# A change to a kernel

A Trainium2 kernel in raw Bass. Each change is traced through the code before it is run; then its result is given, and at the end why.

## The inputs

From the reference program:

~~~python
D_MODEL = 1024
BATCH = 1
SEQ = 512
DEPTH = 2
CHUNK = 64
Q_BLOCK = 128
EPS = 1e-6
D_PLE = 256
D_FF = 2816
A_HEADS = 8
A_KV_HEADS = 2
A_HEAD_DIM = 64
A_WINDOW = 128
A_WINDOW_CHUNKS = A_WINDOW // CHUNK
S5_CH = 256
S5_GROUP = 16
S5_GROUPS = S5_CH // S5_GROUP
S5_STATE = 64
C_HEADS = 8
C_HEAD_DIM = 64
C_Q_RANK = 256
C_KV_RANK = 128
IDX_HEADS = 4
IDX_DIM = 64
TOPK_MAX = 256
D_HEADS = 4
D_HEAD_DIM = 64
EV_WIDTHS = (A_HEADS * A_HEAD_DIM, A_KV_HEADS * A_HEAD_DIM, A_KV_HEADS * A_HEAD_DIM, S5_CH)
EV_IN = A_HEADS * A_HEAD_DIM + 2 * A_KV_HEADS * A_HEAD_DIM + S5_CH
EV_OUT = A_HEADS * A_HEAD_DIM + S5_CH
OD_WIDTHS = (C_Q_RANK, C_KV_RANK, IDX_DIM, IDX_HEADS,
             2 * D_HEADS * D_HEAD_DIM, 2 * D_HEADS * D_HEAD_DIM, 2 * D_HEADS * D_HEAD_DIM)
OD_IN = C_Q_RANK + C_KV_RANK + IDX_DIM + IDX_HEADS + 6 * D_HEADS * D_HEAD_DIM
OD_OUT = C_HEADS * C_HEAD_DIM + 2 * D_HEADS * D_HEAD_DIM
kernel_name = 'hybrid_streaming_encoder'
~~~

The reference program's inputs, by name, type and shape:

~~~text
x: float32 [1, 512, 1024]
p: float32 [2, 1, 512, 256]
norms: float32 [2, 4, 1024]
ffn_w_gate: float32 [2, 2, 1024, 2816]
ffn_w_up: float32 [2, 2, 1024, 2816]
ffn_w_down: float32 [2, 2, 2816, 1024]
ple_w_gate: float32 [2, 1024, 1024]
ple_w_proj: float32 [2, 256, 1024]
ev_w_in: float32 [1, 1024, 1024]
ev_w_out: float32 [1, 768, 1024]
a_sinks: float32 [1, 8]
s5_lam_re: float32 [1, 16, 64]
s5_lam_im: float32 [1, 16, 64]
s5_log_dt: float32 [1, 16]
s5_b_re: float32 [1, 16, 64, 16]
s5_b_im: float32 [1, 16, 64, 16]
s5_c_re: float32 [1, 16, 16, 64]
s5_c_im: float32 [1, 16, 16, 64]
s5_d: float32 [1, 16, 16]
s5_w_glu: float32 [1, 256, 256]
od_w_in: float32 [1, 1024, 1988]
od_w_out: float32 [1, 1024, 1024]
c_q_norm: float32 [1, 256]
c_kv_norm: float32 [1, 128]
c_w_uq: float32 [1, 256, 512]
c_w_uk: float32 [1, 128, 8, 64]
c_w_uv: float32 [1, 128, 8, 64]
c_w_qidx: float32 [1, 256, 256]
d_lam_q1: float32 [1, 64]
d_lam_k1: float32 [1, 64]
d_lam_q2: float32 [1, 64]
d_lam_k2: float32 [1, 64]
d_head_norm: float32 [1, 128]
final_norm: float32 [1024]
~~~

## The kernel

This version passes the check below. Parts that the changes do not touch are left out, as marked.

~~~python
from contextlib import ExitStack
import math
import concourse.bass as bass
from concourse import mybir
F32 = mybir.dt.float32
F32R = mybir.dt.float32r
I32 = mybir.dt.int32
ACT = mybir.ActivationFunctionType
ALU = mybir.AluOpType
AX_X = mybir.AxisListType.X
MULT, ADD, SUB = ALU.mult, ALU.add, ALU.subtract
P = 128
D = 1024
T = 512
FF = 2816
KD = D // P
# ... lines 17 to 21 left out
GROUP = 4
QB = 128
NQ = T // QB
CH = 64
HD = 64
# ... lines 27 to 29 left out
LOWEST = -3e38
# ... lines 31 to 33 left out
NORMS = 9
# ... lines 35 to 44 left out
STARTS = tuple(sum(LENGTHS[:i]) for i in range(len(LENGTHS) + 1))
# ... lines 46 to 49 left out
IDX = 4
# ... lines 51 to 63 left out
def encoder(nc, A, out):
    with ExitStack() as ctx:
# ... lines 66 to 68 left out
        def sem(name):
            return ctx.enter_context(nc.semaphore(name))
# ... lines 71 to 78 left out
        t1, at_t1 = sb("t1", [P, 2, T])
        t2, at_t2 = sb("t2", [P, 2, T])
        square, at_square = sb("square", [P, 2, T])
        rstd, _ = sb("rstd", [P, T])
        std, at_std = sb("std", [P, T])
        sumsq, at_sumsq = sb("sumsq", [P, T])
        ident, _ = sb("ident", [P, P])
        ones, _ = sb("ones", [P, P])
        minus, _ = sb("minus", [P, 1])
        gains, _ = sb("gains", [P, NORMS, KD])
        eps, _ = sb("eps", [P, 1])
        s5_par, _ = sb("s5_par", [P, 3, S5_J])
        sc, _ = sb("sc", [P, 40, S5_J])
        stat, _ = sb("stat", [P, 8, 16])
# ... lines 93 to 152 left out
        kept = [over(f"kept{m}", [P, (m + 1) * QB], a)
# ... lines 154 to 175 left out
        result = over("result", [P, KD, T], free_lo)
        first_sq = over("first_sq", [P, KD, T], free_lo)
        ps = ctx.enter_context(nc.psum_tensor("ps", [P, 8, T], F32))
        scratch_u = nc.dram_tensor("scratch_u", [S5_G * S5_P, S5_L, S5_C], F32).ap()
        scratch_y = nc.dram_tensor("scratch_y", [S5_G * S5_P, S5_L, S5_C], F32).ap()
# ... lines 181 to 184 left out
        h_loaded = [sem(f"h_loaded{i}") for i in range(KD // 2)]
# ... lines 186 to 189 left out
        h_ready = sem("h_ready")
        x_hi_ready = sem("x_hi_ready")
        x_lo_ready = sem("x_lo_ready")
        sum_step = sem("sum_step")
# ... lines 194 to 198 left out
        z_ready = sem("z_ready")
        p_loaded = sem("p_loaded")
        p_hi_ready = sem("p_hi_ready")
        p_ready = sem("p_ready")
        ple_scaled = sem("ple_scaled")
        ple_gate = sem("ple_gate")
# ... lines 205 to 210 stand in the diff
        tab = sem("tab")
        tab_act = sem("tab_act")
        tab_pe = sem("tab_pe")
        tab_taps = sem("tab_taps")
        tab_zero = sem("tab_zero")
        tab_c = sem("tab_c")
# ... lines 217 to 225 left out
        ev = {n: sem(f"ev_{n}") for n in ("v_turned", "v_ready", "scores", "max", "bias", "exp",
                                          "sink_exp", "recip", "normed", "turned",
                                          "turned_copied", "pv", "hi", "lo")}
        od_s = {n: sem(f"od_{n}") for n in (
            "w_loaded", "sq_step", "ssq", "std", "rstd", "latent", "prep", "prep_read", "lam",
            "index_step", "sel_step", "const", "scores", "masked", "bias", "exp",
# ... lines 232 to 236 left out
        def turn_of(first, j, i=0):
            return i + (first + j) // SLOTS
        def split_hi(act, first, j, i=0):
# ... lines 240 to 245 left out
            act.activation(w_hi[:, slot], raw[:, slot], ACT.Copy).then_inc(hi_ready, 1)
        def split_lo(dve, first, j, i=0):
# ... lines 248 to 250 left out
            dve.wait_ge(hi_ready, i * 4 + (first + j + 1))
            dve.tensor_tensor(w_lo[:, slot], raw[:, slot], w_hi[:, slot].bitcast(F32), SUB)\
               .then_inc(split_ready, 1)
        def z_base(n):
            return 0 if n == 1 else EV_IN
# ... lines 256 to 261 stand in the diff
            dve.wait_ge(x_hi_ready, KD * n + k + 1)
            if n == 0:
                dve.wait_ge(h_loaded[k // 2], 16)
            dve.scalar_tensor_tensor(out=x_lo[:, k], in0=h[:, k], scalar=gains[:, n, k:k + 1],
                                     in1=x_hi[:, k].bitcast(F32), op0=MULT, op1=SUB)\
               .then_inc(x_lo_ready, 1)
        def reciprocal_root(dve, n):
            dve.wait_ge(std_ready, n + 1)
            dve.reciprocal(rstd[:], std[:]).then_inc(rstd_ready, 1)
            dve.wait_ge(rstd_ready, n + 1)
        def ffn_up_dve(dve, f, n, first):
            s = ffn_sems[f]
            def gate(i, b):
                dve.wait_ge(chunk_used, i * 4 + (first + 2 * b + 1))
                dve.tensor_tensor(t1[:, b], ps[:, 2 * b], rstd[:], MULT).then_inc(s["gate_scaled"], 1)
            def up(i, b):
                dve.wait_ge(chunk_used, i * 4 + (first + 2 * b + 2))
                dve.tensor_tensor(t2[:, b], ps[:, 2 * b + 1], rstd[:], MULT)\
# ... lines 280 to 282 left out
                dve.tensor_tensor(t2[:, b], t2[:, b], t1[:, b], MULT).then_inc(s["prod_done"], 1)
            def low(i, b):
                dve.wait_ge(s["act_hi_ready"], i * 2 + (b + 1))
                span = bass.ds((i * 2 + b) * T, T)
                dve.tensor_tensor(act_lo[:, span], t2[:, b], act_hi[:, span].bitcast(F32), SUB)\
                   .then_inc(s["act_ready"], 1)
            def two_tiles(i, peeled=False):
                split_lo(dve, first, AHEAD, i)
                split_lo(dve, first, AHEAD + 1, i)
                if peeled:
                    reciprocal_root(dve, n)
# ... lines 294 to 304 left out
        def down_dve(dve, n, first, steps, q, scale, after=None, beside=()):
            def update(k):
                group, d = divmod(k, GROUP)
                if d < GROUP - 1:
# ... lines 309 to 311 left out
                dve.scalar_tensor_tensor(out=h[:, k], in0=ps[:, (4, 0)[group] + d], scalar=scale,
                                         in1=h[:, k], op0=MULT, op1=ADD).then_inc(h_ready, 1)
            def low(k):
                if n < NORMS - 1:
# ... lines 316 to 325 left out
            for j in range(steps):
                split_lo(dve, first, AHEAD + steps + j)
                if j < GROUP:
# ... lines 329 to 331 left out
                elif j - GROUP < len(beside):
                    beside[j - GROUP](dve)
                if after and j == AFTER:
                    after(dve)
            for k in range(min(steps, GROUP), KD):
                update(k)
                low(k - 1)
            low(KD - 1)
# ... lines 340 to 346 stand in the diff
                   .then_inc(ple_term, 1)
                dve.wait_ge(ple_term, KD * layer + k + 1)
                dve.tensor_tensor(h[:, k], h[:, k], t2[:, k % 2], ADD).then_inc(h_ready, 1)
            for j, what in enumerate(PLE_ORDER):
                if what != "G1":
                    split_lo(dve, first, AHEAD + j)
                if what[0] == "G":
                    k = int(what[1])
                    if k == 0:
                        split_lo(dve, first, AHEAD + j + 1)
                        reciprocal_root(dve, n)
# ... lines 358 to 363 stand in the diff
                        gained_lo(dve, n + 1, 0)
                    finish(k)
            if n + 1 < NORMS - 1:
                for k in range(1, KD):
                    gained_lo(dve, n + 1, k)
        def scale_tile(dve, n, first, j, bank, dsts):
            dve.wait_ge(chunk_used, first + j + 1)
            for dst, rows in dsts:
                last = dve.tensor_tensor(dst, ps[rows, bank], rstd[rows], MULT)
            last.then_inc(z_ready, 1)
        def ev_in_dve(dve, n, first):
            everything = slice(0, P)
            dsts = [u_ch[:, 0], u_ch[:, 1], k_pad[:, CH:], v_pad[:, CH:]] + [zq[:, i] for i in range(4)]
            for j in range(EV_IN):
                if j != 1:
                    split_lo(dve, first, AHEAD + j)
                if j == 0:
                    split_lo(dve, first, AHEAD + 1)
                    reciprocal_root(dve, n)
# ... lines 383 to 403 left out
        def cmul(do, temps, o_re, o_im, a_re, a_im, b_re_, b_im_, shape, sign=1):
# ... lines 405 to 415 left out
            if sign < 0:
                do(a, a, b, ADD)
                do(o_im, a, minus[:, 0:1].unsqueeze(2).to_broadcast(shape), MULT)
            else:
                do(o_im, a, b, ADD)
        def dve_cmul(dve, *args):
            cmul(lambda o, a, b, op: tab_do(dve, dve.tensor_tensor(o, a, b, op)), (m_a, m_b), *args)
        def s5_exp(do, dve, dst, src, n):
            k, r, a = row(K_, n), row(RES, n), row(ACC, n)
            do(dve.tensor_scalar(k, src, 1.0 / math.log(2.0), ROUND, MULT, ADD))
            do(dve.tensor_scalar(k, k, ROUND, None, SUB))
            do(dve.tensor_scalar(k, k, -126.0, 127.0, ALU.max, ALU.min))
            do(dve.scalar_tensor_tensor(out=r, in0=k, scalar=-LN2[0], in1=src, op0=MULT, op1=ADD))
            do(dve.scalar_tensor_tensor(out=r, in0=k, scalar=-LN2[1], in1=r, op0=MULT, op1=ADD))
            do(dve.tensor_scalar(a, r, 1.0 / 5040, 1.0 / 720, MULT, ADD))
            for c in (1.0 / 120, 1.0 / 24, 1.0 / 6, 0.5, 1.0, 1.0):
                do(dve.tensor_tensor(a, a, r, MULT))
                do(dve.tensor_scalar(a, a, c, None, ADD))
# ... lines 434 to 527 left out
        def ev_dve(dve):
# ... lines 529 to 533 left out
            def biggest(m):
# ... lines 535 to 542 left out
                dve.tensor_tensor(stat[:, 6 + m % 2, 0:HEADS], stat[:, m % 2, 0:HEADS], sc[:, SINKS],
                                  ADD).then_inc(ev["bias"], 1)
# ... lines 545 to 582 left out
            dve.tensor_tensor(s_im[:, :, 1:], rot[2][:], rot[3][:], ADD).then_inc(s5["state_ready"], 1)
# ... lines 584 to 594 left out
            for t in range(S5_T):
                dve.scalar_tensor_tensor(
# ... lines 597 to 600 left out
                    op0=MULT, op1=ADD).then_inc(s5["skip_done"], 1)
# ... lines 602 to 609 left out
        def od_in_dve(dve, n, first):
            half, whole = slice(0, HD), slice(0, P)
            for j in range(OD_IN):
# ... lines 613 to 621 left out
                elif j == 3:
                    rows = slice(HD, HD + IDX)
# ... lines 624 to 627 left out
                if j == 8:
                    dve.wait_ge(od_s["std"], 2)
                    for i in range(2):
                        dve.reciprocal(sm[3 + i][:], sm[3 + i][:]).then_inc(od_s["rstd"], 1)
                    dve.wait_ge(od_s["rstd"], 2)
# ... lines 633 to 636 left out
        def od_dve(dve):
# ... lines 638 to 642 left out
            dve.tensor_reduce(sc[:, LAM, 0:2], lam_prod[:], AX_X, ADD).then_inc(od_s["lam"], 1)
            dve.wait_ge(od_s["lam"], 3)
            dve.scalar_tensor_tensor(out=sc[:, LAM, 2:3], in0=sc[:, LAM, 1:2], scalar=-LAM_INIT,
                                     in1=sc[:, LAM, 0:1], op0=ADD, op1=SUB).then_inc(od_s["lam"], 1)
# ... lines 647 to 650 left out
            for b, m in enumerate(CHOOSING):
                keys = (m + 1) * QB
                for i in range(IDX):
# ... lines 654 to 657 left out
                    dve.scalar_tensor_tensor(
                        out=kept[b][:], in0=sm[i][:, 0:keys], scalar=weight,
                        in1=kept[b][:] if i else causal[:, T - keys:], op0=MULT, op1=ADD).then_inc(od_s["index_step"], 1)
# ... lines 661 to 692 left out
            def mask(u):
                kind, m, hh = UNITS[u]
                keys = (m + 1) * QB
                for s in JOBS_OF[u]:
# ... lines 697 to 701 left out
                    dve.tensor_tensor_reduce(
                        out=sm[s % len(sm)][:, 0:keys], in0=ps[:, s % 3, 0:keys], in1=added,
                        scale=1.0, scalar=LOWEST, op0=ADD, op1=ALU.max,
                        accum_out=job[:, 0, s:s + 1]).then_inc(od_s["masked"], 1)
                for s in JOBS_OF[u]:
                    dve.wait_ge(od_s["masked"], s + 1)
                    dve.tensor_scalar(job[:, 1, s:s + 1], job[:, 0, s:s + 1], -SCALE, None, MULT)\
                       .then_inc(od_s["bias"], 1)
            def recip(u):
                for s in JOBS_OF[u]:
                    dve.wait_ge(od_s["exp"], s + 1)
                    dve.reciprocal(job[:, 3, s:s + 1], job[:, 2, s:s + 1]).then_inc(od_s["recip"], 1)
            def combine(u):
                if UNITS[u][0] != "d":
                    return
                keys = (UNITS[u][1] + 1) * QB
# ... lines 718 to 722 left out
                dve.scalar_tensor_tensor(out=one, in0=two, scalar=job[:, 3, t:t + 1], in1=one,
                                         op0=MULT, op1=ADD).then_inc(od_s["normed"], 1)
            def out_lo(m):
                dve.wait_ge(od_s["c_hi"], m + 1)
                span = [a[:, 0:4 * T].rearrange("p (i t) -> p i t", i=4)[:, :, m * QB:(m + 1) * QB]
# ... lines 728 to 736 left out
            for u in range(len(UNITS)):
# ... lines 738 to 748 left out
                if u == NORM_AT + 6:
                    dve.wait_ge(od_s["d_std"], 1)
                    dve.reciprocal(stat[:, 5], stat[:, 4]).then_inc(od_s["d_rstd"], 1)
# ... lines 752 to 757 left out
                if u - NORM_AT - 10 in range(4):
                    i = u - NORM_AT - 10
                    dve.wait_ge(od_s["d_hi"], i + 1)
                    span = slice((4 + i) * T, (5 + i) * T)
                    dve.tensor_tensor(act_lo[:, span], od[:, i], act_hi[:, span].bitcast(F32), SUB)\
                       .then_inc(od_s["d_lo"], 1)
            out_lo(NQ - 1)
        @block.vector
        def _(dve):
            dve.wait_ge(gains_loaded, 16)
            split_lo(dve, 0, 0)
            for k in range(KD):
# ... lines 770 to 778 left out
            ffn_up_dve(dve, 1, 2, STARTS[3])
            down_dve(dve, 3, STARTS[3] + FFN_UP, NF // 2, 2, 0.5, lambda v: embedding_lo(v, 0))
            ple_dve(dve, 0, 3, STARTS[4])
            ffn_up_dve(dve, 2, 4, STARTS[5])
            down_dve(dve, 5, STARTS[5] + FFN_UP, NF // 2, 3, 0.5)
            od_dve(dve)
# ... lines 785 to 795 stand in the diff
            for slot in range(SLOTS):
                sp.dma_start(raw[:, slot], A["weights"][slot]).then_inc(raw_loaded[slot], 16)
                if slot == 0:
                    sp.wait_ge(h_loaded[1], 16)
            sp.dma_start(s5_par[:], A["s5_par"]).then_inc(s5_loaded, 16)
            sp.dma_start(params[:], A["params"]).then_inc(param_loaded, 16)
            sp.dma_start(sc[:, SINKS], A["sinks"]).then_inc(param_loaded, 16)
            turns = CHUNKS // SLOTS
            with sp.Fori(1, turns, 1) as i:
                for slot in range(SLOTS):
                    sp.wait_ge(split_ready, i * SLOTS + (slot - SLOTS + 1))
                    sp.dma_start(raw[:, slot], A["weights"][bass.ds(i * SLOTS + slot, 1)]
                                 .rearrange("a p b f -> (a p) b f")).then_inc(raw_loaded[slot], 16)
            for c in range(turns * SLOTS, CHUNKS):
# ... lines 810 to 818 stand in the diff
            if n == 0:
                for k in range(1, KD):
                    pool.wait_ge(first_squared, k + 1)
                    if k > 1:
                        pool.wait_ge(sum_step, k - 1)
# ... lines 824 to 830 stand in the diff
                    pool.tensor_tensor(sumsq[:], h[:, 0], h[:, 0], MULT).then_inc(sum_step, 1)
                    done += 1
                    continue
                pool.tensor_tensor(square[:, k % 2], h[:, k], h[:, k], MULT).then_inc(sum_step, 1)
                pool.wait_ge(sum_step, done + 1)
                pool.tensor_tensor(sumsq[:], sumsq[:], square[:, k % 2], ADD).then_inc(sum_step, 1)
                done += 2
                pool.wait_ge(sum_step, done)
# ... lines 839 to 842 left out
        def s5_outputs_pool(pool):
# ... lines 844 to 853 left out
            do(c0_im[:], c0_im[:], minus[:, 0:1].unsqueeze(2).to_broadcast(FULL), MULT)
            TAB["outputs"] = steps[0]
        def ev_pool(pool):
# ... lines 857 to 868 left out
            for m in range(NQ):
                pool.wait_ge(ev["recip"], m + 1)
                pool.tensor_tensor(prob[:, m % 2], prob[:, m % 2],
                                   stat[:, 4 + m % 2, 0:HEADS].unsqueeze(2)
                                   .to_broadcast([P, HEADS, P]), MULT).then_inc(ev["normed"], 1)
        def load_embedding(pool, layer, segment):
            pool.wait_ge(chunk_used, STARTS[segment + 1] - NF // 2 + 3)
            pool.dma_start(p_raw[:], A["pT"][layer].rearrange("(k p) t -> p k t", p=P))\
                .then_inc(p_loaded, 16)
        def od_pool(pool):
# ... lines 879 to 891 left out
            pool.tensor_tensor(sm[0][:], sm[0][:], sm[1][:], ADD).then_inc(od_s["sq_step"], 1)
            for u, (kind, m, hh) in enumerate(UNITS):
                s = JOBS_OF[u][0]
                keys = (m + 1) * QB
# ... lines 896 to 898 left out
                if u - NORM_AT in range(4):
                    i = u - NORM_AT
                    pool.wait_ge(od_s["d_copied"], NQ)
                    pool.tensor_tensor(sq_d[:, i], od[:, i], od[:, i], MULT)\
                        .then_inc(od_s["d_sq"], 1)
                if u - NORM_AT - 7 in range(4):
                    i = u - NORM_AT - 7
                    pool.wait_ge(od_s["d_rstd"], 1)
                    blocks = [P, NQ, QB]
                    pool.tensor_tensor(sq_d[:, i].rearrange("p (m q) -> p m q", m=NQ),
                                       ident[:].unsqueeze(1).to_broadcast(blocks),
                                       stat[:, 5, NQ * i:NQ * i + NQ].unsqueeze(2)
                                       .to_broadcast(blocks), MULT).then_inc(od_s["d_diag"], 1)
        @block.gpsimd
        def _(pool):
            pool.memset(eps[:], EPS).then_inc(const_ready, 1)
            pool.memset(ones[:], 1.0).then_inc(const_ready, 1)
            pool.memset(minus[:], -1.0).then_inc(const_ready, 1)
            pool.memset(ident[:], 0.0).then_inc(const_ready, 1)
            pool.wait_ge(const_ready, 4)
            pool.affine_select(out=ident[:], in_=ident[:], compare_op=ALU.not_equal, fill=1.0,
# ... lines 920 to 927 left out
            load_embedding(pool, 0, 3)
            sum_squares(pool, 3)
            sum_squares(pool, 4)
            sum_squares(pool, 5)
            od_pool(pool)
            sum_squares(pool, 6)
# ... lines 934 to 939 stand in the diff
                           scale=1.0 / D).then_inc(std_ready, 1)
        def gained_hi(act, n, k):
            if n == 0:
                act.wait_ge(h_loaded[k // 2], 16)
            else:
                act.wait_ge(h_ready, tiles_before(n, k))
            act.activation(x_hi[:, k], h[:, k], ACT.Copy, scale=gains[:, n, k:k + 1])\
               .then_inc(x_hi_ready, 1)
        def ffn_up_act(act, f, n, first, split=True):
            s = ffn_sems[f]
            def silu(tile, b):
                act.wait_ge(s["gate_scaled"], tile + 1)
                act.activation(t1[:, b], t1[:, b], ACT.Silu).then_inc(s["silu_done"], 1)
            def product_hi(tile, b):
                act.wait_ge(s["prod_done"], tile + 1)
                act.activation(act_hi[:, bass.ds(tile * T, T)], t2[:, b], ACT.Copy)\
                   .then_inc(s["act_hi_ready"], 1)
            def two_tiles(i, peeled=False):
# ... lines 958 to 960 left out
                if peeled:
                    root(act, n)
# ... lines 963 to 971 left out
        def down_act(act, n, first, steps, after=None, at=AFTER):
# ... lines 973 to 981 left out
            for j in range(steps):
                split_hi(act, first, AHEAD + steps + j)
                if j < GROUP and n < NORMS - 1:
                    gained_hi(act, n, j)
                if after and j == at:
                    after(act)
            if n < NORMS - 1:
                for k in range(min(steps, GROUP), KD):
                    gained_hi(act, n, k)
# ... lines 991 to 997 stand in the diff
                if what[0] == "G":
                    k = int(what[1])
                    if k == 0:
                        split_hi(act, first, AHEAD + j + 1)
                        root(act, n)
# ... lines 1003 to 1008 stand in the diff
                for k in range(1, KD):
                    gained_hi(act, n + 1, k)
        def s5_turned_act(act):
            for half in range(4):
                act.wait_ge(tab_pe, half + 1)
                dst = (w_re, w_im)[half // 2]
                act.activation(dst[:, 4 * (half % 2):4 * (half % 2) + 4],
                               ps[:, 4 + half].rearrange("p (j q) -> p j q", j=4), ACT.Copy)\
                   .then_inc(tab_act, 1)
        def s5_taps_act(act):
            act.wait_ge(tab_pe, 5)
            act.activation(taps[:], ps[0:S5_P, 4:8].rearrange("p b (g x) -> p (b g) x", g=4),
                           ACT.Copy).then_inc(tab_taps, 1)
# ... lines 1022 to 1027 left out
        def ev_in_act(act, n, first):
            for j in range(EV_IN):
                if j != 1:
                    split_hi(act, first, AHEAD + j)
                if j == 0:
                    split_hi(act, first, AHEAD + 1)
                    root(act, n)
                if j in (2, 3):
                    act.wait_ge(z_ready, j - 1)
                    act.activation(u_sc[:, j - 2],
                                   u_ch[:, j - 2].rearrange("p (c s) -> p s c", s=S5_L), ACT.Copy)\
# ... lines 1039 to 1049 left out
        def ev_act(act):
            def exps(m):
                act.wait_ge(ev["bias"], m + 1)
                if m >= 2:
                    act.wait_ge(ev["turned"], m - 1)
                for hh in range(HEADS):
                    act.activation(prob[:, m % 2, hh],
                                   ps[:, 2 * (m % 2) + hh // 4, (hh % 4) * P:(hh % 4 + 1) * P],
                                   ACT.Exp, bias=stat[:, m % 2, hh:hh + 1], scale=SCALE,
                                   accum_out=stat[:, 2 + m % 2, hh:hh + 1]).then_inc(ev["exp"], 1)
                act.activation(stat[:, 6 + m % 2, 0:HEADS], stat[:, 6 + m % 2, 0:HEADS], ACT.Exp)\
                   .then_inc(ev["sink_exp"], 1)
            def turned(m):
# ... lines 1063 to 1065 left out
                act.activation(prob_t[:, m % 2], ps[:, 4:6].rearrange("p b (h q) -> p (b h) q", h=4),
                               ACT.Copy).then_inc(ev["turned_copied"], 1)
            def out_hi(m):
                act.wait_ge(ev["pv"], m + 1)
                act.activation(act_hi[:, 0:4 * T].rearrange("p (i t) -> p i t", i=4)
                               [:, :, m * QB:(m + 1) * QB],
                               ps[:, 6].rearrange("p (i q) -> p i q", i=4), ACT.Copy)\
# ... lines 1073 to 1076 left out
            act.activation(v_band[:], ps[:, 4:6].rearrange("p b (n x) -> p (b n) x", n=4), ACT.Copy)\
# ... lines 1078 to 1084 left out
            rows = scratch_y.rearrange("(j two p) s c -> two (p s) j c", two=2, p=S5_P)
# ... lines 1086 to 1102 left out
            for t in range(S5_T):
# ... lines 1104 to 1106 left out
                act.activation(glu[:, t], ps[:, t], ACT.Sigmoid).then_inc(s5["gate_ready"], 1)
# ... lines 1108 to 1111 left out
        def block_out(act, kind, m):
# ... lines 1113 to 1118 left out
            else:
                act.activation(act_hi[:, 0:4 * T].rearrange("p (i t) -> p i t", i=4)
                               [:, :, m * QB:(m + 1) * QB], src, ACT.Copy).then_inc(od_s["c_hi"], 1)
        def od_act(act):
            first = STARTS[6]
            for j in range(OD_IN):
# ... lines 1125 to 1129 left out
                if j == 7:
                    act.wait_ge(od_s["ssq"], 2)
                    for i, width in enumerate((2 * P, P)):
                        act.activation(sm[3 + i][:], ps[:, 5 + i], ACT.Sqrt, bias=eps[:, 0:1],
                                       scale=1.0 / width).then_inc(od_s["std"], 1)
            act.wait_ge(od_s["lam"], 2)
            act.activation(sc[:, LAM, 0:2], sc[:, LAM, 0:2], ACT.Exp).then_inc(od_s["lam"], 1)
            for number, (kind, i, bank) in enumerate(PREP):
                act.wait_ge(od_s["prep"], number + 1)
                if kind == "weight":
                    last = act.activation(stat[:, 6, 0:NQ * IDX], ps[:, bank, 0:NQ * IDX], ACT.Copy,
                                          scale=IDX ** -0.5)
                elif kind == "index":
# ... lines 1143 to 1145 left out
                    last = act.activation(sm[i % IDX][:, 0:keys], ps[:, bank, 0:keys], ACT.Relu,
                                          scale=HD ** -0.5)
                else:
                    dst = {"q_idx": q_idx, "q": q_t, "k": k_t, "v": v_h, "dv": v_d}[kind]
                    last = act.activation(dst[:, i], ps[:, bank], ACT.Copy)
                last.then_inc(od_s["prep_read"], 1)
            def exps(u):
                keys = (UNITS[u][1] + 1) * QB
                for s in JOBS_OF[u]:
                    act.wait_ge(od_s["bias"], s + 1)
                    buf = sm[s % len(sm)][:, 0:keys]
                    act.activation(buf, buf, ACT.Exp, bias=job[:, 1, s:s + 1], scale=SCALE,
                                   accum_out=job[:, 2, s:s + 1]).then_inc(od_s["exp"], 1)
            def turned(u):
                keys = (UNITS[u][1] + 1) * QB
# ... lines 1161 to 1163 left out
                act.activation(pt[:, u % 2, 0:keys], ps[:, 3 + u % 2, 0:keys], ACT.Copy)\
# ... lines 1165 to 1167 left out
            for u, (kind, m, hh) in enumerate(UNITS):
# ... lines 1169 to 1173 left out
                if u == NORM_AT + 6:
                    act.wait_ge(od_s["d_ssq"], 4)
                    act.activation(stat[:, 4], ps[:, 7, 0:16], ACT.Sqrt, bias=eps[:, 0:1],
                                   scale=1.0 / P).then_inc(od_s["d_std"], 1)
                if u - NORM_AT - 9 in range(4):
                    i = u - NORM_AT - 9
                    act.wait_ge(od_s["d_out"], i + 1)
                    act.activation(act_hi[:, (4 + i) * T:(5 + i) * T], od[:, i], ACT.Copy)\
                       .then_inc(od_s["d_hi"], 1)
            block_out(act, "c", NQ - 1)
        @block.scalar
        def _(act):
            x_rows = A["xT"].rearrange("(k p) t -> p k t", p=P)
            for i in range(KD // 2):
# ... lines 1188 to 1192 left out
            for k in range(1, KD):
# ... lines 1194 to 1196 left out
            for k in range(KD):
                act.activation(first_sq[:, k], h[:, k], ACT.Square).then_inc(first_squared, 1)
# ... lines 1199 to 1211 left out
            ffn_up_act(act, 1, 2, STARTS[3])
            down_act(act, 3, STARTS[3] + FFN_UP, NF // 2, lambda a: embedding_hi(a, 0))
            ple_act(act, 0, 3, STARTS[4])
            ffn_up_act(act, 2, 4, STARTS[5])
            down_act(act, 5, STARTS[5] + FFN_UP, NF // 2)
            od_act(act)
# ... lines 1218 to 1225 stand in the diff
            if n:
                pe.wait_ge(h_ready, tiles_before(n, GROUP))
            for k in range(KD):
                if n is not None:
                    pe.wait_ge(x_lo_ready, KD * n + k + 1)
                for part, (w, x) in enumerate(((w_hi, rhs[0]), (w_hi, rhs[1]), (w_lo, rhs[0]))):
                    last = pe.matmul(ps[:, bank], w[:, slot, k], x[:, k],
                                     start=(k == 0 and part == 0), stop=(k == KD - 1 and part == 2))
            last.then_inc(chunk_used, 1)
        def down_chunk(pe, first, j, group, start, stop_, rhs_hi, rhs_lo, i=0, whole=True):
            slot = slot_of(first, j)
            pe.wait_ge(split_ready, i * 4 + (first + j + 1))
            for d in range(GROUP):
                for row in range(2):
                    b = row * GROUP + d
# ... lines 1241 to 1244 left out
                if stop_ and d < GROUP - 1 and whole:
                    last.then_inc(tile_done, 1)
            last.then_inc(chunk_used, 1)
        def squares(pe, n):
            pe.wait_ge(sum_step, sums_before(n + 1))
            pe.matmul(ps[:, 3 if n in (3, 7) else 4], ones[:], sumsq[:], start=True, stop=True)\
              .then_inc(ssq_ready, 1)
        def ffn_up_pe(pe, f, n, first):
            s = ffn_sems[f]
            for j in range(4):
                in_chunk(pe, first, j, j, n=n if j == 0 else None)
                if j == (2 if n == 0 else 1):
                    squares(pe, n)
# ... lines 1258 to 1294 left out
        def ple_pe(pe, layer, n, first):
            for j, what in enumerate(PLE_ORDER):
                k = int(what[1])
                if what[0] == "P":
                    if k == 0:
                        pe.wait_ge(p_ready, layer + 1)
                        pe.wait_ge(h_ready, tiles_before(n, GROUP - 1))
                    else:
                        pe.wait_ge(ple_term, KD * layer + GROUP)
# ... lines 1304 to 1316 left out
                if k >= GROUP:
                    pe.wait_ge(ple_scaled, KD * layer + k - GROUP + 1)
# ... lines 1319 to 1321 left out
        def z_pe(pe, n, first, tiles, extra=None):
# ... lines 1323 to 1341 left out
        def s5_taps_pe(pe):
            pe.wait_ge(tab_c, TAB["outputs"])
            pe.wait_ge(tab_act, 5)
            for g in range(S5_G):
                j, rows = g // 2, slice(S5_N * (g % 2), S5_N * (g % 2) + S5_N)
# ... lines 1347 to 1355 left out
        def ev_pe(pe):
            def scores(m):
                if m >= 2:
                    pe.wait_ge(ev["exp"], HEADS * (m - 1))
                for kv in range(2):
                    rows = slice(HD * kv, HD * kv + HD)
# ... lines 1362 to 1380 left out
            def values(m):
# ... lines 1382 to 1384 left out
                for half in range(2):
                    cols = slice(CH * half, CH * half + CH)
                    for kv in range(2):
                        rows = slice(HD * kv, HD * kv + HD)
# ... lines 1389 to 1396 left out
            for part, w in enumerate((w_re, w_im)):
                for g in range(S5_G):
                    j, rows = g // 2, slice(S5_N * (g % 2), S5_N * (g % 2) + S5_N)
# ... lines 1400 to 1415 left out
            for g in range(S5_G):
                j, rows = g // 2, slice(S5_N * (g % 2), S5_N * (g % 2) + S5_N)
# ... lines 1418 to 1433 left out
        def gates_pe(pe):
            pe.wait_ge(tab_in, 80)
            pe.wait_ge(s5["gelu_done"], 1)
            pe.wait_ge(ev["exp"], HEADS * NQ)
# ... lines 1438 to 1442 left out
        def od_norms_pe(pe, j):
            if j == 6:
                pe.wait_ge(od_s["sq_step"], 4)
                pe.matmul(ps[:, 5], ones[:], sm[0][:], start=True, stop=True).then_inc(od_s["ssq"], 1)
                pe.matmul(ps[:, 6], ones[:], sm[2][:], start=True, stop=True).then_inc(od_s["ssq"], 1)
        def od_pe(pe):
# ... lines 1449 to 1452 left out
            for number, (kind, i, bank) in enumerate(PREP):
# ... lines 1454 to 1461 left out
                elif kind == "weight":
                    rows = slice(HD, HD + IDX)
# ... lines 1464 to 1466 left out
                elif kind == "index":
                    m, head = divmod(i, IDX)
                    rows = slice(HD * (head % 2), HD * (head % 2) + HD)
# ... lines 1470 to 1484 left out
            def scores(u):
                kind, m, hh = UNITS[u]
                queries, keys = slice(m * QB, (m + 1) * QB), (m + 1) * QB
                for n, s in enumerate(JOBS_OF[u]):
                    if s >= 3:
                        pe.wait_ge(od_s["masked"], s - 2)
                    half = n if kind == "d" else hh % 2
                    rows = slice(HD * half, HD * half + HD)
# ... lines 1493 to 1498 left out
            def turn(u):
# ... lines 1500 to 1507 left out
                for kb in range(m + 1):
                    last = pe.transpose(ps[:, 3 + u % 2, kb * QB:(kb + 1) * QB],
                                        sm[s % len(sm)][:, kb * QB:(kb + 1) * QB], ident[:])
                last.then_inc(od_s["turned"], 1)
            def values(u):
                kind, m, hh = UNITS[u]
                pe.wait_ge(od_s["turned_copied"], u + 1)
                if hh == 0:
                    if kind == "d" and m >= 2:
                        pe.wait_ge(od_s["d_copied"], m - 1)
                    if kind == "c" and m < 2:
                        pe.wait_ge(od_s["d_copied"], NQ - 1 + m)
                    if kind == "c" and m >= 2:
                        pe.wait_ge(od_s["c_lo"], m - 1)
                for kb in range(m + 1):
                    if kind == "d":
                        dst = ps[:, 5 + m % 2, hh * QB:(hh + 1) * QB]
                        lhs = v_d[:, kb, hh * P:(hh + 1) * P]
                    else:
                        rows = slice(HD * (hh % 2), HD * (hh % 2) + HD)
                        dst = ps[rows, 5 + m % 2, (hh // 2) * QB:(hh // 2 + 1) * QB]
                        lhs = v_h[:, kb, hh * HD:(hh + 1) * HD]
                    last = pe.matmul(dst, lhs, pt[:, u % 2, kb * QB:(kb + 1) * QB],
# ... lines 1531 to 1535 left out
            for u in range(len(UNITS)):
# ... lines 1537 to 1541 left out
                if u - NORM_AT - 2 in range(4):
                    i = u - NORM_AT - 2
                    pe.wait_ge(od_s["d_sq"], i + 1)
                    for b in range(NQ):
                        last = pe.matmul(ps[:, 7, NQ * i + b:NQ * i + b + 1],
                                         sq_d[:, i, b * QB:(b + 1) * QB], ones[:, 0:1],
                                         start=True, stop=True)
                    last.then_inc(od_s["d_ssq"], 1)
                if u - NORM_AT - 8 in range(4):
# ... lines 1551 to 1554 left out
                    pe.matmul(ps[:, 7], ones[:], sq_d[:, i], start=True, stop=True)\
# ... lines 1556 to 1558 left out
        def _(pe):
# ... lines 1560 to 1562 left out
            def ev_ready(pe, m):
                if m == 0:
                    pe.wait_ge(ev["lo"], NQ)
# ... lines 1566 to 1574 left out
            od_pe(pe)
            def od_ready(pe, m):
                if m == 0:
                    pe.wait_ge(od_s["c_lo"], NQ)
                if m == 2:
                    pe.wait_ge(od_s["d_lo"], 4)
# ... lines 1581 to 1588 stand in the diff
def _row_pairs(np, w):
    k, m = w.shape
    a = w.reshape(k // (2 * P), 2, P, m // (GROUP * P), GROUP, P).transpose(3, 0, 2, 1, 4, 5)
    return a.reshape(-1, P, BLOCKS, P)
def _heads(np, w, axis):
    order = [i + 4 * kv for i in range(4) for kv in range(2)]
# ... lines 1595 to 1597 left out
def layout(np, x):
# ... lines 1599 to 1601 left out
        both = np.stack([gate, up], 1).reshape(-1, P, BLOCKS, P)
# ... lines 1603 to 1613 left out
    od = np.concatenate([od[:, :452], np.zeros((D, 60), od.dtype), od[:, 452:]], 1)
# ... lines 1615 to 1629 left out
    gains = np.concatenate([g["norms"].reshape(8, D), g["final_norm"][None]], 0)
    arrays = {
        "xT": g["x"][0].T, "pT": g["p"][:, 0].transpose(0, 2, 1), "weights": weights,
        "gains": gains.reshape(NORMS, KD, P).transpose(2, 0, 1),
# ... lines 1634 to 1646 left out
def kernel(**inputs):
# ... lines 1648 to 1654 left out
    out = nc.dram_tensor("out", (D, T), F32, kind="ExternalOutput").ap()
    encoder(nc, A, out)
    r = run_bass_kernel_spmd(nc, [{"in_" + k: v for k, v in arrays.items()}], core_ids=[0])
    return np.ascontiguousarray(r.results[0]["out"].T).reshape(1, T, D)
~~~

## The check

Each version is built for the chip and then run in the instruction-level simulator with its race detector on. The run must end, and the outputs must be finite and agree with the reference within bounds. A version can fail by a data race, a semaphore race, a deadlock, NaN or inf, wrong values, a read of memory that it has not written, or a refusal by the build. The simulator fills memory that was never written with NaN and refuses most reads of bytes that still belong to an earlier tile. The race detector takes semaphore waits and drains, with what follows from them, as order. Queue order serves between TensorE's matmuls and transposes, except in the row-tile case below; on another engine it does not order a compute instruction's write after an earlier compute instruction's read, whatever the distance. It also counts as data races, when nothing orders them, two engines on one PSUM bank and 32-partition quadrant, reads included; two matmuls from different row tiles of one tiling mode into one bank and quadrant; and two Pool instructions in which different Q7 cores both read or both write the same 16 partitions, the cores being counted from each operand's start partition. A wait on an engine's compute instruction covers its earlier compute instructions. Most reads of SBUF or PSUM bytes last written under another tensor's name are refused, padding included.

## Change 1, to the kernel above

~~~diff
--- before.py
+++ after.py
@@ -205,6 +205,8 @@
         ple_term = sem("ple_term")
         stored = sem("stored")
         out_ready = sem("out_ready")
+        end = {n: sem(f"end_{n}") for n in ("square", "sums", "std", "rstd", "diag", "spread",
+                                            "copied", "gained", "out")}
         ffn_sems = [{n: sem(f"ffn{i}_{n}") for n in (
             "gate_scaled", "silu_done", "up_scaled", "prod_done", "act_hi_ready", "act_ready")}
             for i in range(4)]
@@ -256,6 +258,7 @@
         def tiles_before(n, k):
             return KD * (n - 1) + k + 1
         AFTER = 8
+        POOL_OUT = 2
         def sums_before(n):
             return 0 if n == 0 else KD - 1 + (2 * KD - 1) * (n - 1)
         def gained_lo(dve, n, k):
@@ -340,7 +343,16 @@
         def embedding_lo(dve, layer):
             dve.wait_ge(p_hi_ready, layer + 1)
             dve.tensor_tensor(p_lo[:], p_raw[:], p_hi[:].bitcast(F32), SUB).then_inc(p_ready, 1)
-        def ple_dve(dve, layer, n, first):
+        def ple_dve(dve, layer, n, first, last=False):
+            def finish_halves(k):
+                for half in range(2):
+                    cols = slice(half * T // 2, (half + 1) * T // 2)
+                    dve.wait_ge(ple_gate, KD * layer + k + 1 + half)
+                    dve.tensor_tensor(t2[:, k % 2, cols], ps[:, 4 + k % GROUP, cols],
+                                      t1[:, k % 2, cols], MULT).then_inc(ple_term, 1)
+                    dve.wait_ge(ple_term, KD * layer + k + 1 + half)
+                    dve.tensor_tensor(h[:, k, cols], h[:, k, cols], t2[:, k % 2, cols], ADD)\
+                       .then_inc(h_ready, 1)
             def finish(k):
                 dve.wait_ge(ple_gate, KD * layer + k + 1)
                 dve.tensor_tensor(t2[:, k % 2], ps[:, 4 + k % GROUP], t1[:, k % 2], MULT)\
@@ -358,6 +370,13 @@
                     dve.wait_ge(chunk_used, first + j + 1)
                     if k >= GROUP:
                         dve.wait_ge(chunk_used, first + PLE_ORDER.index("P1") + 1)
+                    if last and k == KD - 1:
+                        for half in range(2):
+                            cols = slice(half * T // 2, (half + 1) * T // 2)
+                            dve.tensor_tensor(t1[:, k % 2, cols], ps[:, k % GROUP, cols],
+                                              rstd[:, cols], MULT).then_inc(ple_scaled, 1)
+                        finish_halves(k)
+                        continue
                     dve.tensor_tensor(t1[:, k % 2], ps[:, k % GROUP], rstd[:], MULT)\
                        .then_inc(ple_scaled, 1)
                     if k == KD - 1 and n + 1 < NORMS - 1:
@@ -785,11 +804,19 @@
             down_dve(dve, 6, STARTS[7], OD_OUT // 2, 4, 1.0)
             ffn_up_dve(dve, 3, 6, STARTS[8])
             down_dve(dve, 7, STARTS[8] + FFN_UP, NF // 2, 5, 0.5, lambda v: embedding_lo(v, 1))
-            ple_dve(dve, 1, 7, STARTS[9])
-            reciprocal_root(dve, 8)
-            for k in range(KD):
+            ple_dve(dve, 1, 7, STARTS[9], last=True)
+            dve.wait_ge(end["std"], 1)
+            dve.reciprocal(stat[:, 5, 0:NQ], stat[:, 4, 0:NQ]).then_inc(end["rstd"], 1)
+            dve.wait_ge(end["rstd"], 1)
+            blocks = [P, NQ, QB]
+            dve.tensor_tensor(t1[:, 0].rearrange("p (m q) -> p m q", m=NQ),
+                              ident[:].unsqueeze(1).to_broadcast(blocks),
+                              stat[:, 5, 0:NQ].unsqueeze(2).to_broadcast(blocks), MULT)\
+               .then_inc(end["diag"], 1)
+            dve.wait_ge(end["spread"], 1)
+            for k in range(POOL_OUT, KD):
                 dve.scalar_tensor_tensor(out=result[:, k], in0=h[:, k], scalar=gains[:, 8, k:k + 1],
-                                         in1=rstd[:], op0=MULT, op1=MULT).then_inc(out_ready, 1)
+                                         in1=ps[:, 1], op0=MULT, op1=MULT).then_inc(out_ready, 1)
         @block.sync
         def _(sp):
             sp.dma_start(gains[:], A["gains"]).then_inc(gains_loaded, 16)
@@ -810,9 +837,11 @@
                 sp.wait_ge(split_ready, c - SLOTS + 1)
                 sp.dma_start(raw[:, c % SLOTS], A["weights"][c]).then_inc(raw_loaded[c % SLOTS], 16)
             rows = out.rearrange("(k p) t -> p k t", p=P)
-            for k in range(0, KD, 2):
-                sp.wait_ge(out_ready, k + 2)
+            for k in range(POOL_OUT, KD, 2):
+                sp.wait_ge(out_ready, k + 2 - POOL_OUT)
                 sp.dma_start(rows[:, k:k + 2], result[:, k:k + 2]).then_inc(stored, 16)
+            sp.wait_ge(end["out"], POOL_OUT)
+            sp.dma_start(rows[:, 0:POOL_OUT], result[:, 0:POOL_OUT]).then_inc(stored, 16)
             sp.wait_ge(stored, 16 * KD // 2)
         def sum_squares(pool, n):
             done = sums_before(n)
@@ -824,7 +853,7 @@
                     pool.tensor_tensor(sumsq[:], first_sq[:, 0] if k == 1 else sumsq[:],
                                        first_sq[:, k], ADD).then_inc(sum_step, 1)
                 return
-            for k in range(KD):
+            for k in range(KD - 1 if n == NORMS - 1 else KD):
                 pool.wait_ge(h_ready, tiles_before(n, k))
                 if k == 0:
                     pool.wait_ge(ssq_ready, n)
@@ -934,6 +963,14 @@
             load_embedding(pool, 1, 8)
             sum_squares(pool, 7)
             sum_squares(pool, 8)
+            for k in range(POOL_OUT):
+                pool.tensor_scalar(result[:, k], h[:, k], gains[:, 8, k:k + 1], None, MULT)\
+                    .then_inc(end["gained"], 1)
+            pool.wait_ge(end["copied"], 1)
+            pool.wait_ge(end["gained"], POOL_OUT)
+            for k in range(POOL_OUT):
+                pool.tensor_tensor(result[:, k], result[:, k], rstd[:], MULT)\
+                    .then_inc(end["out"], 1)
         def root(act, n):
             act.wait_ge(ssq_ready, n + 1)
             act.activation(std[:], ps[:, 3 if n in (3, 7) else 4], ACT.Sqrt, bias=eps[:, 0:1],
@@ -991,7 +1028,7 @@
         def embedding_hi(act, layer):
             act.wait_ge(p_loaded, 16 * (layer + 1))
             act.activation(p_hi[:], p_raw[:], ACT.Copy).then_inc(p_hi_ready, 1)
-        def ple_act(act, layer, n, first):
+        def ple_act(act, layer, n, first, last=False):
             for j, what in enumerate(PLE_ORDER):
                 if what != "G1":
                     split_hi(act, first, AHEAD + j)
@@ -1003,6 +1040,13 @@
                     if k == KD - 1 and n + 1 < NORMS - 1:
                         act.wait_ge(chunk_used, first + len(PLE_ORDER))
                         gained_hi(act, n + 1, 0)
+                    if last and k == KD - 1:
+                        for half in range(2):
+                            cols = slice(half * T // 2, (half + 1) * T // 2)
+                            act.wait_ge(ple_scaled, KD * layer + k + 1 + half)
+                            act.activation(t1[:, k % 2, cols], t1[:, k % 2, cols], ACT.Sigmoid)\
+                               .then_inc(ple_gate, 1)
+                        continue
                     act.wait_ge(ple_scaled, KD * layer + k + 1)
                     act.activation(t1[:, k % 2], t1[:, k % 2], ACT.Sigmoid).then_inc(ple_gate, 1)
             if n + 1 < NORMS - 1:
@@ -1218,8 +1262,18 @@
             down_act(act, 6, STARTS[7], OD_OUT // 2)
             ffn_up_act(act, 3, 6, STARTS[8])
             down_act(act, 7, STARTS[8] + FFN_UP, NF // 2, lambda a: embedding_hi(a, 1))
-            ple_act(act, 1, 7, STARTS[9])
-            root(act, 8)
+            ple_act(act, 1, 7, STARTS[9], last=True)
+            act.activation(stat[:, 6, 0:1], eps[:, 0:1], ACT.Sqrt)
+            for half in range(2):
+                cols = slice(half * T // 2, (half + 1) * T // 2)
+                act.wait_ge(h_ready, tiles_before(8, KD - 1) + half)
+                act.activation(std[:, cols], h[:, KD - 1, cols], ACT.Square)\
+                   .then_inc(end["square"], 1)
+            act.wait_ge(end["sums"], 1)
+            act.activation(stat[:, 4, 0:NQ], ps[:, 0, 0:NQ], ACT.Sqrt, bias=eps[:, 0:1],
+                           scale=1.0 / D).then_inc(end["std"], 1)
+            act.wait_ge(end["spread"], 1)
+            act.activation(rstd[:], ps[:, 1], ACT.Copy).then_inc(end["copied"], 1)
         def in_chunk(pe, first, j, bank, i=0, n=None, rhs=(x_hi, x_lo)):
             slot = slot_of(first, j)
             pe.wait_ge(split_ready, i * 4 + (first + j + 1))
@@ -1581,8 +1635,18 @@
             down_pe(pe, STARTS[7], OD_OUT // 2, od_ready)
             ffn_pe(pe, 3, 6, STARTS[8])
             ple_pe(pe, 1, 7, STARTS[9])
-            pe.wait_ge(h_ready, tiles_before(8, KD - 1))
-            squares(pe, 8)
+            pe.wait_ge(ple_scaled, 2 * KD - 1)
+            pe.wait_ge(sum_step, sums_before(9) - 2)
+            for m in range(NQ):
+                pe.matmul(ps[:, 0, m:m + 1], sumsq[:, m * QB:(m + 1) * QB], ones[:, 0:1],
+                          start=(m == 0), stop=False, skip_group_check=True)
+            for m in range(NQ):
+                pe.wait_ge(end["square"], 1 + m // 2)
+                last = pe.matmul(ps[:, 0, m:m + 1], std[:, m * QB:(m + 1) * QB], ones[:, 0:1],
+                                 start=False, stop=(m == NQ - 1), skip_group_check=True)
+            last.then_inc(end["sums"], 1)
+            pe.wait_ge(end["diag"], 1)
+            pe.matmul(ps[:, 1], ones[:], t1[:, 0], start=True, stop=True).then_inc(end["spread"], 1)
 def _out_tiles(np, w):
     k, m = w.shape
     return w.reshape(k // P, P, m // P, P).transpose(2, 1, 0, 3)
~~~

### Trace

1. The hunks, in order.
- New semaphores `end[...]`; the constant `POOL_OUT = 2`.
- `ple_dve(last)`: `finish_halves` works on `t1[:, 1]`, `t2[:, 1]`, `h[:, 7]` and bank 7 in column halves, with `ple_gate`, `ple_term`, `h_ready`.
- `ple_dve`, k = 7: `t1[:, 1]` from bank 3 in halves, `ple_scaled` twice.
- Vector tail: `stat[:, 5, 0:4]`, a diagonal in `t1[:, 0]`, `result[:, 2..7]` from `ps[:, 1]`.
- Sync: stores rows 2..7 on `out_ready`, rows 0..1 on `end["out"]`.
- `sum_squares`: for n = 8 only k = 0..6.
- Pool tail: `result[:, 0..1]` from `h`, `gains`, `rstd`.
- `ple_act(last)`: Sigmoid in halves.
- Scalar tail: `stat[:, 6, 0:1]`, squares into `std`, Sqrt of bank 0 into `stat[:, 4]`, copy of bank 1 into `rstd`.
- Tensor tail: eight one-column matmuls into bank 0, one matmul into bank 1.

2. Counts in the halved tile (layer 1, k = 7). Before it, `ple_scaled`, `ple_gate` and `ple_term` stand at 15; the halves bring 16 and 17. The waits `KD * layer + k + 1 + half` give 16 and 17, matching. `tiles_before(8, 7)` = 64, so `h_ready` reaches 64 and 65, and ScalarE waits for `64 + half`. Pool's last wait is `tiles_before(8, 6)` = 63. `sums_before(8)` = 112; k = 0 adds 1 and k = 1..6 add 12, giving 125. `sums_before(9) - 2` = 127 − 2 = 125. All agree.

3. Order inside the halves. The half-1 product reads `t1[:, 1, 256:512]` after `ple_gate` ≥ 17, and the Sigmoid follows `ple_scaled` ≥ 17. The columns of the two halves are disjoint. The writes to `t1[:, 1]` and `t2[:, 1]` follow finish(5) reads, which the `ple_term` wait in finish(6) (value 15) covers. The two reads of bank 3 are both on VectorE. Closed by those waits.

4. Bank 0 writes. Bank 0 was last read by VectorE at k = 4 (`ple_scaled` 13); ScalarE's `root(act, 7)` reads bank 3. `pe.wait_ge(ple_scaled, 15)` covers banks 0 and 1 (k = 5, value 14). During these matmuls VectorE reads banks 3 and 7 only, so no shared bank.

5. Accumulation in bank 0. The Trainium skill page "PSUM — Partial Sum Buffer" states that a first matmul clears the written-bits over the whole bank on the written quadrants, and that later ones overwrite where the bit is clear. The output spans 128 partitions. m = 0 clears and writes column 0; m = 1..3 overwrite their columns; the second loop adds onto set bits. Column m, partition q then holds the sum over features for token 128m + q. `sumsq` covers k = 0..6 and `std` holds `h[:, 7]` squared, so all 1024 features are counted once.

6. `std` as square buffer. Is the write ordered after `reciprocal_root(dve, 7)` reads `std`? ScalarE waits on `h_ready` ≥ 64, a later VectorE instruction, which covers it. Blocks m = 0, 1 use columns 0..255 and wait for `end["square"]` ≥ 1; m = 2, 3 wait for 2. The split is right.

7. `stat` accesses. `stat[:, 6, 0:1]` is written with no wait; earlier VectorE reads of row 6 in `od_dve` precede later VectorE increments that ScalarE has waited on (`ple_scaled` 17). `stat[:, 4, 0:4]` follows `end["sums"]`; the reciprocal follows `end["std"]`. The write of `stat[:, 5]` follows Pool's read in `od_pool` through `sum_step` 125, `end["sums"]` and `end["std"]`. `eps` was set at the start.

8. The diagonal. `t1[:, 0]` was last touched by the Sigmoid at k = 6 and finish(6), covered by the `ple_gate` and `ple_term` waits. `ones.T @ t1[:, 0]` gives every partition the per-token factor, 512 columns, one bank. Values are right.

9. Bank 1 readers. After `end["spread"]` reaches 1, two engines start at once:
- VectorE: `dve.wait_ge(end["spread"], 1)`, then six `scalar_tensor_tensor(... in1=ps[:, 1] ...)` for k = 2..7, over all 128 partitions.
- ScalarE: `act.wait_ge(end["spread"], 1)`, then `act.activation(rstd[:], ps[:, 1], ACT.Copy)`, over all 128 partitions.
Does anything order the two? VectorE never waits on `end["copied"]`; only Pool does. ScalarE never waits on `out_ready`; only the sync engine does. Both waits name the same matmul and nothing else. The check counts two engines on one bank and quadrant as a race, reads included, and the Trainium skill page "PSUM — Partial Sum Buffer" records ScalarE reads against VectorE reads on one bank and quadrant raising the collision error on every run. This is a data race on bank 1, in all four quadrants, on every schedule.

10. Pool tail. The first `tensor_scalar` writes `result[:, 0]` with no wait of its own; it follows Pool's wait for `h_ready` ≥ 63 and `sum_step` 125. `h[:, 0..1]` are final by then. `result` lies over `free_lo`, as does `first_sq`; most of the lines that say what else occupies those bytes are left out. The second pass waits for `end["copied"]` and `end["gained"]` ≥ 2. All operands are SBUF and start at partition 0, so each core keeps its own partitions. ScalarE's write of `rstd` follows VectorE's last reads of it through `end["diag"]` and `end["spread"]`.

11. Operands. Each VectorE `scalar_tensor_tensor` has one PSUM input; matmul outputs are fp32 in PSUM; the one-column form with `ones[:, 0:1]` has shapes [128, 128] and [128, 1]. The keyword `skip_group_check` is new, and the Trainium skill does not say anything about it; no printed line shows a refusal.

12. Stores and removed waits. `out_ready` waits are 2, 4, 6 against six increments; four DMAs give `stored` = 64 = `16 * KD // 2`. The removed `ssq_ready` 9, `std_ready` 9 and `rstd_ready` 9 waits all go with their producers; Pool's `ssq_ready` ≥ 8 is met by `squares(pe, 7)`. No cycle among the `end` semaphores: square, sums, std, rstd, diag, spread, copied, out run in a chain.

13. Weighing. Counts, values and the wait chain close. The one certain fault is step 9: ScalarE's copy and VectorE's products read `ps[:, 1]` with no order between them. A conflict over the bytes under `result` is only possible and is of the same kind. The forecast is a data race on PSUM bank 1 near the end of the run.

Verdict before the run: it fails with a data race (chance of passing: 4 in 100).

### Result

The version failed with a data race.

~~~text
PsumBankConflict: PSUM bank conflict (core 0): Activation READ(ps) and the earlier DVE READ(ps) both use PSUM bank 1, partitions 0-31, and nothing orders them: the earlier instruction is DVE instruction #1590 and engine Activation is only synchronized with DVE instructions through #1584.
Prior Instruction I-2653 : DVE TensorScalarPtr out=[dt.float32@result_132_set+3584:[[4096, 128], [1, 512]]] in=[dt.float32@h_set+3584:[[4096, 128], [1, 512]], dt.float32@gains_set+71:[[72, 128], [1, 1]], dt.float32@ps_set+512:[[4096, 128], [1, 512]]] op0=AluOpType.mult reverse0=False op1=AluOpType.mult reverse1=False apply_transpose=False is_tensor_scalar_addr=False is_scalar_tensor_tensor=True is_tensor_tensor_scan=False negate_second_output=False  update:S[out_ready]++1
Current Instruction I-4850 : ACT Activation wait:S[end_spread]>=1 out=[dt.float32@rstd_set:[[512, 128], [1, 512]]] in=[dt.float32@ps_set+512:[[4096, 128], [1, 512]], 0, 1, 0] func=ActivationFunctionType.Copy  update:S[end_copied]++1
Prior Instruction Traceback:
  File
~~~

## Trying a fix

Step 9 found this. The message's current instruction is ScalarE's copy into `rstd`; the prior, DVE #1590, is the k = 7 product (`result` offset 3584). ScalarE knows DVE only through #1584. Making VectorE wait for `end["copied"]` orders all six reads after the copy.

~~~diff
--- before.py
+++ after.py
@@ -814,5 +814,5 @@
                               stat[:, 5, 0:NQ].unsqueeze(2).to_broadcast(blocks), MULT)\
                .then_inc(end["diag"], 1)
-            dve.wait_ge(end["spread"], 1)
+            dve.wait_ge(end["copied"], 1)
             for k in range(POOL_OUT, KD):
                 dve.scalar_tensor_tensor(out=result[:, k], in0=h[:, k], scalar=gains[:, 8, k:k + 1],
~~~

`end["copied"]` rises after ScalarE's read of bank 1, which itself follows `end["spread"]`, so VectorE's reads follow both the matmul and the copy. ScalarE's copy waits for nothing after the diagonal, so no cycle arises, and the count stays 1. The remaining risk is a fault after the old stopping point: Pool's second pass over `result[:, 0..1]` or the last stores. Their waits close, so a pass is likely. Chance of passing: 90 in 100.

The patched version passed the check.

The run confirms that this order removes the reported conflict and that no later fault stops the check; the patched version was not run on a chip. The patch cures the fault: VectorE's six reads of bank 1 now follow ScalarE's read, and the missing order between them was the fault. A wait in ScalarE for `out_ready` ≥ 6 would order them the other way. "ScalarE's copy waits for nothing after the diagonal" is false: it waits for the matmul behind `end["spread"]`, but for no VectorE instruction after the diagonal.

## Why change 1 failed

Two engines may not use one PSUM bank and quadrant without order, reads included. The check states this, and the Trainium skill page "PSUM — Partial Sum Buffer" adds that colliding readers mostly got wrong data on trn2, so if the two reads overlap on a chip, its results would likely be harmed too (not run). Before the change the final products read `rstd` from SBUF, so VectorE's tail had no PSUM operand.

The trace in hindsight. The forecast before the first run was right, and step 9 decided it. The counts 16, 17, 64, 65, 125 and 64 for `stored` recount correctly.

Steps 7 and 10 rested partly on left-out lines (the readers of `stat` row 6, the other occupants of `free_lo`), and step 11 left `skip_group_check` open. The build accepted the keyword. The patched version keeps the Pool tail, the `stat` writes and the bank 0 matmuls unchanged, so its simulator run settles those doubts for the check only.

To carry over. When a change lets two engines use one PSUM bank and 32-partition quadrant, for the same columns or for others, check that waits order one access after the other, directly or through a chain, or that the accesses lie in different banks or quadrants. A shared wait on the producing matmul does not order two readers.
